# A change to a kernel

A Trainium2 kernel in raw Bass. Each change is traced through the code before it is run; then its result is given, and at the end why.

## The inputs

From the reference program:

~~~python
D_MODEL = 1024
BATCH = 1
SEQ = 512
DEPTH = 4
N_MIXERS = 4
EPS = 1e-6
CONV_WIDTH = 1024
CONV_K = 3
FOX_HEADS = 8
FOX_HEAD_DIM = 128
FOX_WIDTH = FOX_HEADS * FOX_HEAD_DIM
Q_BLOCK = 128
GDN_HEADS = 8
GDN_HEAD_DIM = 128
GDN_WIDTH = GDN_HEADS * GDN_HEAD_DIM
GDN_CONV_K = 4
GDN_CHUNK = 64
SWA_HEADS = 16
SWA_KV_HEADS = 4
SWA_GROUP = SWA_HEADS // SWA_KV_HEADS
SWA_HEAD_DIM = 64
SWA_WIDTH = SWA_HEADS * SWA_HEAD_DIM
SWA_KV_WIDTH = SWA_KV_HEADS * SWA_HEAD_DIM
WINDOW = 128
ROPE_THETA = 10000.0
N_CONV_LAYERS = (DEPTH + 3) // 4
N_FOX_LAYERS = (DEPTH + 2) // 4
N_GDN_LAYERS = (DEPTH + 1) // 4
N_SWA_LAYERS = DEPTH // 4
DEPTH_2 = 1
N_MEM = 256
SB_HEADS = 8
SB_HEAD_DIM = 64
SB_WIDTH = SB_HEADS * SB_HEAD_DIM
ML_HEADS = 4
ML_HEAD_DIM = 128
ML_WIDTH = ML_HEADS * ML_HEAD_DIM
ML_CONV = 4
ML_CHUNK = 128
XA_HEADS = 4
XA_HEAD_DIM = 128
XA_WIDTH = XA_HEADS * XA_HEAD_DIM
N_BRANCH = 3
D_FF = 2816
FF_CONV = 3
IN_TOTAL = sum(IN_SIZES)
_drawn_inputs = setup_inputs
def setup_inputs(seed=0):
    out = dict(first_inputs(seed))
    for name, value in second_inputs(seed + 1).items():
        if name != "x":
            out[name + "_2"] = value
    return out
def setup_inputs(seed=0):
    import zlib
    import numpy as np
    out = dict(_drawn_inputs(seed))
    spreads = {}
    factors = {'swa_sinks': 8.0,
     'g_mix_2': 4.313,
     'ml_conv_b_2': 64.0,
     'ml_b_i_2': 200.0,
     'ml_g_out_2': 34.358,
     'g_mem_2': 8.0,
     'xa_g_q_2': 8.0,
     'xa_g_k_2': 8.0,
     'g_ffn_2': 13.55,
     'ff_conv_b_2': 27.482}
    for name, (base, spread) in spreads.items():
        noise = np.random.default_rng([zlib.crc32(name.encode()), seed]).standard_normal(out[name].shape)
        drawn = base * np.exp(spread * noise) if base else spread * noise
        out[name] = __import__('jax').numpy.asarray(drawn.astype(out[name].dtype))
    for name, factor in factors.items():
        out[name] = (out[name] * factor).astype(out[name].dtype)
    return out
~~~

## The kernel

This version passes the check below. Parts that the changes do not touch are left out, as marked.

~~~python
from contextlib import ExitStack
import numpy as np
import concourse.bass as bass
from concourse import mybir
P = 128
T = 512
D = 1024
NT = T // P
ND = D // P
MEM = 256
FOX_H = GDN_H = 8
ML_H = XA_H = 4
# ... lines 13 to 19 left out
KU = 8
RAW, SPLIT, BANKS = 3, 3, 3
def stream():
# ... lines 23 to 40 left out
    tile("gdn_w_gates", 0, ND, 32 + GDN_H, "xw2")
    for h in range(GDN_H):
        for part in range(4):
            tile("gdn_w_in", part * GDN_H + h, ND, P, "xw2")
# ... lines 45 to 81 left out
UNITS, TILES = stream()
# ... lines 83 to 119 left out
def block_program(nc, a, out):
# ... lines 121 to 123 left out
    with ExitStack() as ctx:
# ... lines 125 to 149 left out
        ps_att = ctx.enter_context(nc.psum_tensor("ps_att", [P, 4, T], f32))
# ... lines 151 to 178 left out
        def blk(ap, i, n=1):
            return ap[:, i * P:(i + n) * P]
# ... lines 181 to 188 left out
        gdn_rows = nc.dram_tensor("gdn_rows", (2, GDN_H, T), f32, kind="Internal").ap()
# ... lines 190 to 199 left out
        gdn = dict(q=A(2, T), k=A(2, T), v=A(2, T), z=A(2, T), kb=A(T), qd=A(2, T), DT=A(T), LT=A(T), Tm=A(T), U=A(T),
                   QK=A(T), eG=A(2, T), kd=A(T), beta=A(T), g=A(T), u=A(3 + T), t=A(T), n=A(T),
                   S=A(P), cols=A(4, NT, 8), ea=A(1))
        gdn.update(be=gdn["qd"][:, 1, :], el=gdn["qd"][:, 0, :], eg=gdn["qd"][:, 1, :], r1=gdn["DT"], r2=gdn["LT"], r3=gdn["kd"], ones=gdn["QK"],
                   nwT=gdn["LT"], vn=gdn["Tm"], X=[None] + [spare[:, i, :] for i in range(6)], Uc=spare[:, 0, NT * HD:], kbg=spare[:, 6, :], vb=spare[:, 7, :])
# ... lines 205 to 218 left out
        ml.update(g=ml["t2"], ones=ml["rn"], r1=ml["den"])
# ... lines 220 to 255 left out
        def w_piece(n, k, c):
            hi, lo = w_whole(n, KU * P)
            if n in ASIDE:
                part = slice(k % 4 * P, k % 4 * P + P)
                return hi[:, k // 4, part], lo[:, k // 4, part]
            return hi[:, k * c:(k + 1) * c], lo[:, k * c:(k + 1) * c]
# ... lines 262 to 297 left out
        def _(pool):
            pool.memset(v_tmp[:, 0:P], 1.0 / D).then_inc(s("mean_set"), 1)
            for n, (w, i, k0, kc, c, _, _, _, _, t) in enumerate(UNITS):
# ... lines 301 to 303 left out
                elif ASIDE.get(n) == "gdn_w_out":
                    pool.wait_ge(s("gdn_T"), 5 * (GDN_H - 2) + 4)
                elif ASIDE.get(n) == "swa_w_out":
                    pool.wait_ge(s("sm_scores"), SCORES["swa"] + 4 * (ND - 2))
                elif n >= SPLIT:
# ... lines 309 to 311 left out
        def _(dve):
# ... lines 313 to 326 left out
            def subtract(n):
# ... lines 328 to 331 left out
                elif ASIDE.get(n) == "swa_w_out":
                    dve.wait_ge(s("sm_scores"), SCORES["swa"] + 4 * ND)
                hi, lo = w_whole(n, kc * c)
                tt(lo, w_raw(n, kc * c), hi.bitcast(f32), sub).then_inc(s("w_split"), 1)
# ... lines 336 to 349 left out
            def split(src, hi, lo, ready):
                step(dve.tensor_copy(hi, src))
                tt(lo, src, hi.bitcast(f32), sub).then_inc(s(ready), 1)
# ... lines 353 to 365 left out
            def residual(tiles, norm, beside=None, together=0):
# ... lines 367 to 372 left out
                for m in range(ND):
                    if m >= together:
                        added(m)
                    elif m != 1:
# ... lines 377 to 449 left out
            for r in range(FOX_H + 1):
# ... lines 451 to 455 left out
                if h >= 0:
                    st = F["st"]
                    dve.wait_ge(s("fox_cb"), 16 * (h + 1))
                    for i in range(NT):
# ... lines 460 to 463 left out
                        step(tt(blk(F["L"][:, i, :], i), blk(F["L"][:, i, :], i), mat("causal_add"), add))
# ... lines 465 to 541 left out
            first = gdn_tile(0, 0)
# ... lines 543 to 551 left out
            for _ in first:
# ... lines 553 to 555 left out
            for c in range(NT):
                dve.tensor_tensor_scan(blk(F["g"][R8, :], c), blk(F["ones"][R8, :], c), blk(F["r2"][R8, :], c), 0.0, mult, add).then_inc(s("gdn_cumsum"), 1)
# ... lines 558 to 570 left out
            def chunks(ap):
# ... lines 572 to 576 left out
            def gdn_decay(h):
                dve.wait_ge(s("gdn_G"), 16 * (h + 1))
                for c in range(NT):
                    stt(blk(F["DT"], c), blk(F["eG"][:, h % 2, :], c), F["cols"][:, 3, c, h:h + 1], mat("before"), add, mn).then_inc(s("gdn_diff"), 1)
                dve.wait_ge(s("gdn_diff"), NT * (h + 1))
            def gdn_head(h, fill):
# ... lines 583 to 588 left out
                if h == GDN_H - 1:
                    gdn_gate(h - 1)
                dve.wait_ge(s("gdn_tok"), 2 * h + 1)
                step(tt(chunks(F["kbg"]), chunks(ps_att[:, 1, :]), column(1, h), mult))
                tt(chunks(F["kd"]), chunks(ps_att[:, 1, :]), column(2, h), mult).then_inc(s("gdn_kd"), 1)
                dve.wait_ge(s("gdn_tok"), 2 * h + 2)
                tt(chunks(F["vb"]), chunks(ps_att[:, 2, :]), column(0, h), mult).then_inc(s("gdn_vb"), 1)
                dve.wait_ge(s("gdn_vb"), h + 1)
                if 0 < h < GDN_H - 1:
                    gdn_gate(h - 1)
                if h == GDN_H - 1:
# ... lines 600 to 605 left out
                if h == 0:
                    step(dve.memset(chunks(F["U"])[HD:, :, 0:HD], 0.0))
                U0 = chunks(F["Uc"])
                for top in (0, HD):
                    step(tt(U0[top:top + HD], chunks(F["LT"])[top:top + HD, :, top:top + HD], over_chunks(mat("pairs0_ident")[top:top + HD, 0:HD], HD), mult))
# ... lines 611 to 613 left out
                if h == GDN_H - 1:
# ... lines 615 to 617 left out
                for l in range(1, 7):
# ... lines 619 to 629 left out
                    if l < 6:
# ... lines 631 to 636 left out
                        if l == 4 and 0 < h < GDN_H - 1:
                            gdn_out_scale(h - 1)
                        if l == 1 and h == GDN_H - 1:
                            gdn_out_scale(h - 1)
                        if l == 2 and h == GDN_H - 1:
                            step(dve.tensor_copy(y_hi[:, h - 1, :], v_tmp[:]))
                        if l == 4 and h == GDN_H - 1:
# ... lines 644 to 647 left out
                for c in range(NT):
                    dve.wait_ge(s("gdn_vn"), NT * h + c + 1)
                    dve.tensor_copy(blk(F["vn"], c), blk(ps_att[:, 1, :], c)).then_inc(s("gdn_vn_out"), 1)
                    dve.wait_ge(s("gdn_vn_out"), made("gdn_vn_out"))
                    if c == 0 and 0 < h < GDN_H - 1:
# ... lines 653 to 656 left out
                            dve.tensor_copy(F["S"], ps_aux[:, 0:P]).then_inc(s("gdn_state"), 1)
# ... lines 658 to 671 left out
            for r in range(GDN_H + 1):
                done = 0 if r else 3 * ND
                def fill(n):
                    nonlocal done, pieces
                    for _ in range(n):
                        if r < GDN_H and done < 4 * ND:
                            if done % ND == ND - 1:
                                for _ in pieces:
                                    pass
                                pieces = gdn_tile(r, done // ND)
                        done += 1
                        next(pieces, None)
                if r:
                    gdn_head(r - 1, fill)
                while done < 4 * ND:
# ... lines 687 to 693 left out
            gdn_gate(GDN_H - 1)
            gdn_out_scale(GDN_H - 1)
            split(v_tmp[:], y_hi[:, GDN_H - 1, :], y_lo[:, GDN_H - 1, :], "y_ready")
# ... lines 697 to 795 left out
            for m in range(ND):
                if m >= BANKS:
                    swa_added(m)
                elif m != 1:
# ... lines 800 to 889 left out
            for r in range(ML_H + 1):
                h = r - 1
                for part in range(4):
# ... lines 893 to 925 left out
                    if r < ML_H:
# ... lines 927 to 937 left out
                        elif part == 2:
# ... lines 939 to 943 left out
                    elif part == 0:
# ... lines 945 to 1053 left out
        def _(act):
# ... lines 1055 to 1077 left out
            def square(k, m):
# ... lines 1079 to 1082 left out
                elif m > 2:
# ... lines 1084 to 1211 left out
            for c in range(NT):
                activation(blk(F["el"][R8, :], c), blk(F["g"][R8, :], c), ACT.Exp, scale=-1.0, bias=F["g"][R8, (c + 1) * P - 1:(c + 1) * P]).then_inc(s("gdn_eg"), 1)
# ... lines 1214 to 1219 left out
            def gdn_decay(h):
# ... lines 1221 to 1224 left out
                if h < GDN_H - 1:
                    act.wait_ge(s("gdn_state"), (NT - 1) * h)
                    gdn_rows_G(h + 1)
            def gdn_head(h, fill):
                gdn_decay(h)
                fill(GDN_FILL["tok"])
                if h:
                    gdn_rms(h - 1)
                fill(GDN_FILL["squares"])
                use(ACT.Silu)
                t = tile_of("gdn_w_in", 24 + h)
                act.wait_ge(bank_read(t), reads(t))
                activation(F["z"][:, h % 2, :], F["z"][:, h % 2, :], ACT.Silu).then_inc(s("z_silu"), 1)
                fill(GDN_FILL["A"])
                fill(GDN_FILL["U0"])
                act.wait_ge(s("gdn_U0T"), h + 1)
                activation(F["Tm"][:, 0:NT * HD], ps_att[:, 2, 0:NT * HD], ACT.Copy).then_inc(s("gdn_T0"), 1)
                if h < GDN_H - 1:
                    act.wait_ge(s("gdn_A"), 2 * h + 1)
                    gdn_rows_beta(h + 1)
                fill(1)
                for l in range(1, 7):
                    d = 1 << l
                    fill(1)
                    act.wait_ge(s("gdn_XU"), 6 * h + l)
                    U, Uc = F["U"].rearrange("p (c t) -> p c t", c=NT), F["Uc"].rearrange("p (c t) -> p c t", c=NT)
                    if l < 6:
                        activation(F["Uc"].rearrange("p (b two d) -> p b two d", two=2, d=d)[:, :, 1, :],
                                   ps_att[:, 3, 0:P].rearrange("p (b d) -> p b d", d=d), ACT.Copy).then_inc(s("gdn_U"), 1)
                    else:
                        activation(U[0:HD, :, HD:], ps_att[0:HD, 3, 0:NT * HD].rearrange("p (c t) -> p c t", c=NT), ACT.Copy).then_inc(s("gdn_U"), 1)
                    if l == 5:
                        act.wait_ge(s("gdn_U"), 7 * h + 5)
                        activation(U[0:HD, :, 0:HD], Uc[0:HD], ACT.Copy)
                        activation(U[HD:, :, HD:], Uc[HD:], ACT.Copy).then_inc(s("gdn_U"), 1)
                    fill(LEVEL_FILL[l])
                act.wait_ge(s("gdn_w"), h + 1)
                activation(F["nwT"], ps_att[:, 2, :], ACT.Copy, scale=-1.0).then_inc(s("gdn_nw"), 1)
                fill(1)
                for c in range(NT):
                    fill(1)
                if h < GDN_H - 1:
                    use(ACT.Exp)
                act.wait_ge(s("gdn_out"), h + 1)
                activation(sq[:, 0, :], ps_att[:, 0, :], ACT.Square).then_inc(s("gdn_osq"), 1)
# ... lines 1270 to 1276 left out
            for r in range(GDN_H + 1):
                done = 0 if r else 3 * ND
                def fill(n):
                    nonlocal done, pieces
                    for _ in range(n):
                        if r < GDN_H and done < 4 * ND:
                            if done % ND == ND - 1:
                                for _ in pieces:
                                    pass
                                pieces = gdn_tile(r, done // ND)
                        done += 1
                        next(pieces, None)
                if r:
                    gdn_head(r - 1, fill)
                while done < 4 * ND:
# ... lines 1292 to 1296 left out
            gdn_rms(GDN_H - 1)
            act.wait_ge(s("mem_in"), 16)
            for m in range(4):
                act.activation(mem_sq[:, m * T:(m + 1) * T], memx[:, 2 * m:2 * m + 2, :].rearrange("p a b -> p (a b)"), ACT.Square).then_inc(s("mem_sq"), 1)
            for m in range(ND):
                act.activation(memv[0][:, m, :], memx[:, m, :], ACT.Copy, scale=col("g_mem_2", m)).then_inc(s("mem_hi"), 1)
            norm([tile_of("gdn_w_out", m) for m in range(ND)])
            F = swa
            for kt in range(2):
                act.wait_ge(s("swa_k"), kt + 1)
                for g in range(2):
                    for to in (0, HD):
                        last = activation(F["k"][to:to + HD, 2 * kt + g, :], F["z"][g * HD:(g + 1) * HD, 1 + kt, :], ACT.Copy)
                last.then_inc(s("swa_kdup"), 1)
            for vt in range(2):
                act.wait_ge(s("v_turned"), VT["swa"] + vt + 1)
                activation(F["v"][:, vt, :], ps_aux[:], ACT.Copy).then_inc(s("swa_v"), 1)
            def swa_raw(j):
                t = tile_of("swa_w_in", j)
                act.wait_ge(s("swa_qcos"), j + 1)
                half = HD // 2
                for to in range(0, P, half):
                    last = activation(F["qr"][to:to + half, :], ps_lin[to ^ half:(to ^ half) + half, t % BANKS, :], ACT.Copy, scale=1.0 if to & half else -1.0)
                last.then_inc(bank_read(t), 1)
            def swa_silu(j):
                use(ACT.Silu)
                act.wait_ge(bank_read(tile_of("swa_w_in", 12 + j)), reads(tile_of("swa_w_in", 12 + j)))
                activation(F["z"][:, j % 3, :], F["z"][:, j % 3, :], ACT.Silu).then_inc(s("z_silu"), 1)
            def swa_turned(j):
                if j:
                    act.wait_ge(s("sm_out"), 8 + j)
                for half in range(2):
                    for pairs in range(2):
                        act.wait_ge(s("sm_turned"), SCORES["swa"] + 2 * (2 * j + half) + pairs + 1)
                        b0, nb = (0, 3) if pairs == 0 else (3, 4)
                        activation(F["PT"][:, half, b0:b0 + nb, :].rearrange("p b c -> p (b c)"), ps_att[:, 2 * half + pairs, 0:nb * P], ACT.Copy).then_inc(s("swa_pt"), 1)
            swa_raw(0)
            swa_silu(0)
            for j in range(ND):
                use(ACT.Exp)
                for half in range(2):
                    n, L, st = 2 * j + half, F["L"][2 * half + j % 2], F["st"][:, 4 * half:4 * half + 4, :]
                    act.wait_ge(s("sm_max"), SM["swa"] + n + 1)
                    activation(L[:, 0, P:], L[:, 0, P:], ACT.Exp, bias=st[:, 0, 0:1], accum_out=st[:, 1, 0:1])
# ... lines 1341 to 1350 stand in the diff
                for i in range(1, NT):
                    last = activation(L[:, i, :], L[:, i, :], ACT.Copy, scale=st[:, 3, i:i + 1])
                last.then_inc(s("swa_p1"), 1)
                if j < ND - 1:
                    swa_silu(j + 1)
            swa_turned(ND - 1)
            act.wait_ge(s("swa_pt"), 4 * ND)
            for m in range(ND):
                t = tile_of("swa_w_out", m)
                act.wait_ge(bank_read(t), reads(t))
                if m == 0:
                    act.wait_ge(s("ss_done"), 4)
                if m > 2:
                    act.wait_ge(s("sq_added"), 3 * (ND - 1) + 2 * (m - 2))
                at = 1 + m % 2 if m else 0
                activation(sq[:, at, :], x[:, m, :], ACT.Square).then_inc(s("sq_ready"), 1)
                activation(sq2[:, at, :], x[:, m, :], ACT.Square, scale=col("final_norm_w", m)).then_inc(s("sq_ready"), 1)
            use(ACT.Exp)
            act.wait_ge(s("sq_added"), 5 * (ND - 1))
            act.wait_ge(s("ss_done"), 5)
            step(activation(sq2[:, 1, :], ps_aux[:], ACT.Ln, bias=EPS))
            activation(sq2[:, 2, :], sq2[:, 1, :], ACT.Exp, scale=-1.0).then_inc(s("final_root"), 1)
            activation(rstd_final[:], sq2[:, 1, :], ACT.Exp, scale=-0.5).then_inc(s("rstd_ready"), 1)
            act.wait_ge(s("rstd_ready"), made("rstd_ready"))
            act.wait_ge(s("mix_mean"), 1)
            root(sq2[:, 1, :], sq2[:, 0, :], "rstd_ready")
            norm_no[0] += 2
            act.wait_ge(bank_read(tile_of("w_mem_kv_2", XA_H - 1)), reads(tile_of("w_mem_kv_2", XA_H - 1)))
            activation(sq[:, 0:2, :].rearrange("p a b -> p (a b)"), mem_k.rearrange("p a b -> p (a b)"), ACT.Square).then_inc(s("xa_ksq"), 1)
            F = ml
            R4 = slice(0, 4)
            act.wait_ge(s("softplus_in"), 3)
            step(activation(F["em"][R4, :], F["r1"][R4, :], ACT.Abs))
            step(activation(F["em"][R4, :], F["em"][R4, :], ACT.Exp, scale=-1.0))
            activation(F["em"][R4, :], F["em"][R4, :], ACT.Ln, bias=1.0).then_inc(s("softplus_out"), 1)
            act.wait_ge(s("softplus_out"), made("softplus_out"))
            for g in range(2):
                act.wait_ge(s("xa_kss"), g + 1)
                root(F["ST"][:, g * T:(g + 1) * T], ps_att[:, g, :], "xa_krn")
            def ml_row(i, h):
                act.dma_start(F[("M", "em")[i]], ml_rows[i, h].partition_broadcast(P)).then_inc(s(("ml_M", "ml_m")[i]), 16)
            act.wait_ge(s("rows_ready"), 3)
# ... lines 1393 to 1469 left out
                sb_logs(2 * j + 1)
                sb_weights(2 * j)
                if j == SB_H // 2 - 1:
                    act.wait_ge(s("sb_o"), j)
                    xa_square(0)
                    xa_square(1)
                sb_weights(2 * j + 1)
            F = xa
            def xa_root(h):
                act.wait_ge(s("xa_qss"), h + 1)
                if h:
                    act.wait_ge(s("xa_q"), h)
                root(F["n"], ps_aux[:], "xa_qrn")
            def gate(n):
                act.wait_ge(bank_read(tile_of("w_gate", n)), reads(tile_of("w_gate", n)))
                activation(mg["sg"][:, n % 2, :], mg["sg"][:, n % 2, :], ACT.Tanh, scale=0.5).then_inc(s("gate_tanh"), 1)
            xa_square(2)
            xa_root(0)
            xa_square(XA_H - 1)
            for h in range(XA_H):
                st = F["st"]
                if h < XA_H - 1:
                    xa_root(h + 1)
                act.wait_ge(s("sm_max"), SM["xa"] + h + 1)
                for i in range(NT):
                    last = activation(F["L"][:, i, :], ps_att[:, i // 2, (i % 2) * MEM:(i % 2 + 1) * MEM], ACT.Exp, scale=XA_HD ** -0.5, bias=st[:, 0, i:i + 1], accum_out=st[:, 1, i:i + 1])
                last.then_inc(s("sm_exp"), 1)
                gate(2 * h)
                gate(2 * h + 1)
            for n in range(2 * XA_H, 3 * ND):
                gate(n)
            norm([tile_of("w_o_2", m) for m in range(ND)])
            for c in range(NF):
                act.wait_ge(s("ff_gate"), c + 1)
                activation(ff["s"][:, c % 2, :], ff["tg"][:, c % 2, :], ACT.Silu).then_inc(s("ff_silu"), 1)
                act.wait_ge(s("ff_silu"), made("ff_silu"))
        @block.tensor
        def _(pe):
            waited = {}
            def need(name, n):
                if n > waited.get(name, 0):
                    pe.wait_ge(s(name), n)
                    waited[name] = n
            at = [0, 0]
            y_layer = {"conv_w_out": 0, "fox_w_out": 1, "gdn_w_out": 2, "swa_w_out": 3}
            def project(chunks):
                for _ in range(chunks):
                    n, k = at
                    weight, i, k0, kc, c, operand, tokens, first, last, t = UNITS[n]
                    bank, kk = t % BANKS, k0 + k
                    if k == 0:
                        need("w_split", n + 1)
                        if first and t >= BANKS:
                            need(f"evacuated{bank}", reads(t - BANKS))
                    if operand.startswith("xw"):
                        need("xw_ready", ND * int(operand[2:]) + kk + 1)
                        hi, lo = xw_hi[:, kk, :], xw_lo[:, kk, :]
                    elif operand == "mem":
                        need("mem_ready", kk + 1)
                        hi, lo = (z[:, (kk % 2) * MEM:(kk % 2 + 1) * MEM] for z in y_at(8 + kk // 2))
                    else:
                        base = {"w_ml_out_2": 4, "w_xa_out_2": 8}.get(operand, 0)
                        ready = {"w_sb_out_2": ("sb_y", kk + 1), "w_ml_out_2": ("ml_y", kk + 1), "w_xa_out_2": ("xa_y", kk + 1),
                                 "merged": ("merged", kk + 1), "u": ("u_ready", kk + 1)}.get(operand)
                        need(*(ready or ("y_ready", ND * y_layer[weight] + kk + 1)))
                        hi, lo = u_at(kk) if operand == "u" else y_at(base + kk)
                    wh, wl = w_piece(n, k, c)
                    o = ps_lin[0:c, bank, 0:tokens]
                    pe.matmul(o, wh, hi, start=first and k == 0, stop=False)
                    pe.matmul(o, wh, lo, start=False, stop=False)
                    ins = pe.matmul(o, wl, hi, start=False, stop=last and k == kc - 1)
                    if k == kc - 1:
                        ins.then_inc(s("unit_done"), 1)
                    at[:] = (n, k + 1) if k < kc - 1 else (n + 1, 0)
            def three_one(k, j):
                n = at[0] + j
                weight, i, _, kc, c, operand, tokens, first, last, t = UNITS[n]
                if k == 0:
                    need("w_split", n + 1)
                    need(f"evacuated{t % BANKS}", reads(t - BANKS))
                need("y_ready", ND * y_layer[weight] + k + 1)
                wh, wl = w_hi[:, n % SPLIT, k * c:(k + 1) * c], w_lo[:, n % SPLIT, k * c:(k + 1) * c]
                o = ps_lin[0:c, t % BANKS, 0:tokens]
                pe.matmul(o, wh, y_hi[:, k, :], start=k == 0, stop=False)
                pe.matmul(o, wh, y_lo[:, k, :], start=False, stop=False)
                ins = pe.matmul(o, wl, y_hi[:, k, :], start=False, stop=k == kc - 1)
                if k == kc - 1:
                    ins.then_inc(s("unit_done"), 1)
            def three(k0, k1):
                for k in range(k0, k1):
                    for j in range(BANKS):
                        three_one(k, j)
                if k1 == ND:
                    at[:] = (at[0] + BANKS, 0)
            def tile(n=1):
                for _ in range(n):
                    t = UNITS[at[0]][9]
                    while at[0] < len(UNITS) and UNITS[at[0]][9] == t:
                        project(1)
            aux_reader = [("rstd_ready", 1)]
            def aux(reader, n):
                last, aux_reader[0] = aux_reader[0], (reader, n)
                return s(last[0]), last[1]
            def mm(o, l, r, start=True, stop=True):
                return pe.matmul(o, l, r, start=start, stop=stop)
            def mm_last(o, l, r, start=True, stop=True):
                n = r.shape[1] - P
                mm(o[:, 0:n], l, r[:, 0:n], start, False)
                return mm(o[:, n:], l, r[:, n:], False, stop)
            def tr(o, i, n=P):
                return pe.transpose(o, i, mat("ident")[0:n, 0:n])
            def sum_squares(k):
                pe.wait_ge(*aux("rstd_ready", k + 1))
                pe.wait_ge(s("sq_added"), (ND - 1) * k)
                mm_last(ps_aux[:], mat("mean_d"), sq[:, 0, :]).then_inc(s("ss_done"), 1)
# ... lines 1585 to 1589 left out
            def first_tile(t, k):
                need("w_split", t + 1)
                need("xw_ready", k + 1)
                wh, wl = w_hi[:, t, k * P:(k + 1) * P], w_lo[:, t, k * P:(k + 1) * P]
                pe.matmul(ps_lin[:, t, :], wh, xw_hi[:, k, :], start=k == 0, stop=False)
                pe.matmul(ps_lin[:, t, :], wh, xw_lo[:, k, :], start=False, stop=False)
# ... lines 1596 to 1612 left out
            for r in range(FOX_H + 1):
# ... lines 1614 to 1617 left out
                if h >= 0:
# ... lines 1619 to 1622 left out
                    for i in range(NT):
                        (mm_last if i == NT - 1 else mm)(ps_att[:, i, 0:(i + 1) * P], blk(F["q"][:, b, :], i), F["k"][:, b, 0:(i + 1) * P]).then_inc(s("sm_scores"), 1)
# ... lines 1625 to 1628 left out
                if h >= 0:
                    pe.wait_ge(bank_read(tile_of("fox_w_in", 16 + h)), reads(tile_of("fox_w_in", 16 + h)))
                    pe.wait_ge(*aux("v_out", h + 1))
                    for i in range(NT):
                        last = tr(blk(ps_aux, i), blk(F["v"][:, b, :], i))
                        if i == NT - 1:
                            last.then_inc(s("v_turned"), 1)
                if r < FOX_H:
                    tile()
                else:
                    three(1, 4)
                if h >= 0:
                    pe.wait_ge(s("fox_scored"), NT * (h + 1))
                    for j in range(NT):
                        for i in range(j, NT):
                            pe.wait_ge(s("sm_p"), NT * h + i + 1)
                            last = tr(blk(ps_att[:, j, :], i), blk(F["L"][:, i, :], j))
                            if i == NT - 1:
                                last.then_inc(s("sm_turned"), 1)
                if r < FOX_H:
                    tile()
                else:
                    three(4, 5)
                if h >= 0:
                    pe.wait_ge(*aux("head_out", h + 1))
                    for j in range(NT):
                        pe.wait_ge(s("fox_pt_act" if j % 2 else "fox_pt_dve"), 2 * h + j // 2 + 1)
                        last = mm(ps_aux[:, j * P:], F["vt"][:, j, :], F["PT"][:, j, j * P:], j == 0, j == NT - 1)
                        if j == NT - 1:
                            last.then_inc(s("sm_out"), 1)
            three(5, ND)
            tile(ND - BANKS)
            tile()
            sum_squares(2)
            F = gdn
            def gdn_columns():
                pe.wait_ge(s("rows_ready"), 2)
                pe.wait_ge(*aux("columns", 1))
                for i, name in enumerate(("beta", "be", "el", "r2")):
                    for c in range(NT):
                        last = tr(ps_aux[:, (i * NT + c) * 8:(i * NT + c + 1) * 8], blk(F[name][0:8, :], c), n=8)
                        if i == 3 and c == NT - 1:
                            last.then_inc(s("rows_turned"), 1)
            def gdn_tile(r, part):
                if part in (1, 2):
                    pe.wait_ge(s("gdn_sq"), 2 * r + part)
                    pe.wait_ge(*aux("gdn_rn", 2 * r + part))
                    mm_last(ps_aux[:], mat("ones"), sq[:, 1, :]).then_inc(s("gdn_ss"), 1)
            def four(o, l, r, start=True, stop=True):
                for c in range(NT):
                    last = mm(blk(o, c), l(c), r(c), start, stop)
                return last
            def gdn_head(h, fill):
                q_, k_, v_ = (F[n][:, h % 2, :] for n in "qkv")
                X, Y, Z, V = (ps_att[:, i, :] for i in range(4))
                B = lambda name: (lambda c: blk(F[name], c))
                fill(1)
                pe.wait_ge(s("gdn_vn_out"), NT * h)
                pe.wait_ge(s("gdn_qk"), 2 * h + 2)
                for c in range(NT):
                    last = tr(blk(Y, c), blk(k_, c))
                last.then_inc(s("gdn_tok"), 1)
                fill(GDN_FILL["tok"] - 1)
                pe.wait_ge(s("gdn_nw"), h)
                pe.wait_ge(s("gdn_silu"), 3 * h + 3)
                for c in range(NT):
                    last = tr(blk(Z, c), blk(v_, c))
                last.then_inc(s("gdn_tok"), 1)
                if h:
                    gdn_squares(h - 1)
                fill(GDN_FILL["squares"])
                fill(GDN_FILL["A"])
                pe.wait_ge(s("gdn_kb"), h + 1)
                pe.wait_ge(s("gdn_osq"), h)
                pe.wait_ge(s("gdn_o"), h)
                four(X, lambda c: blk(k_, c), B("kb")).then_inc(s("gdn_A"), 1)
                pe.wait_ge(s("gdn_kd"), h + 1)
                four(Y, lambda c: blk(k_, c), lambda c: blk(q_, c)).then_inc(s("gdn_A"), 1)
                fill(GDN_FILL["U0"])
                pe.wait_ge(s("gdn_vb"), h + 1)
                pe.wait_ge(s("gdn_U0"), h + 1)
                for c in range(NT):
                    for top in (0, HD):
                        rows = slice(top, top + HD)
                        last = mm(Z[rows, c * HD:(c + 1) * HD], F["Uc"][rows, c * HD:(c + 1) * HD], mat("ident")[rows, rows])
                last.then_inc(s("gdn_U0T"), 1)
                fill(1)
                for l in range(1, 7):
                    d = 1 << l
                    n = HD // 2 if l < 5 else HD
                    tiles = [(c, slice(b, b + n), b, b % HD) for c in range(NT) for b in range(0, P, n)]
                    half = lambda ap, at, i: ap[:, at:at + HD].rearrange("p (b two d) -> p b two d", two=2, d=d)[:, :, i, :]
                    to = lambda ap, c: ap[:, c * HD // 2:(c + 1) * HD // 2].rearrange("p (b d) -> p b d", d=d)
                    if l == 1:
                        pe.wait_ge(s("gdn_T0"), h + 1)
                    else:
                        pe.wait_ge(s("gdn_T"), 5 * h + l - 1)
                    if l < 6:
                        for c, rows, b, off in tiles:
                            last = mm(to(Z[rows], c), F["LT"][rows, c * P + b:c * P + b + n], half(F["Tm"][rows], c * HD, 0))
                    else:
                        for c in range(NT):
                            last = mm(Z[HD:, c * HD:(c + 1) * HD], F["LT"][0:HD, c * P + HD:(c + 1) * P], F["Tm"][0:HD, c * HD:(c + 1) * HD])
                    last.then_inc(s("gdn_XT"), 1)
                    fill(1)
                    if l == 1:
                        pe.wait_ge(s("gdn_QK"), h + 1)
                    else:
                        pe.wait_ge(s("gdn_U"), 7 * h + l - 1)
                    pe.wait_ge(s("gdn_X"), 6 * h + l)
                    if l < 6:
                        for c, rows, b, off in tiles:
                            last = mm(to(Y[rows], c), F["Uc"][rows, c * HD + off:c * HD + off + n], half(F["X"][l][rows], c * HD, 0))
                        last.then_inc(s("gdn_TX"), 1)
                        for c, rows, b, off in tiles:
                            last = mm(to(V[rows], c), F["X"][l][rows, c * HD + off:c * HD + off + n], half(F["Uc"][rows], c * HD, 1))
                    else:
                        for c in range(NT):
                            last = mm(V[0:HD, c * HD:(c + 1) * HD], F["X"][l][HD:, c * HD:(c + 1) * HD], F["Uc"][HD:, c * HD:(c + 1) * HD])
                    last.then_inc(s("gdn_XU"), 1)
                    fill(LEVEL_FILL[l])
                pe.wait_ge(s("gdn_U"), 7 * h + 7)
                mm(blk(Y, 0), blk(F["U"], 0), blk(F["vb"], 0)).then_inc(s("gdn_vn"), 1)
                four(Z, B("kbg"), B("U")).then_inc(s("gdn_w"), 1)
                fill(1)
                for c in range(NT):
                    if c:
                        pe.wait_ge(s("gdn_nw"), h + 1)
# ... lines 1757 to 1763 stand in the diff
                        pe.wait_ge(*aux("gdn_state", (NT - 1) * h + c + 1))
                        mm(ps_aux[:, 0:P], blk(F["kd"], c), blk(F["vn"], c)).then_inc(s("gdn_S"), 1)
                    last = mm(blk(X, c), blk(F["vn"], c), blk(F["QK"], c), not c, True)
# ... lines 1767 to 1773 stand in the diff
                pe.wait_ge(s("gdn_osq"), h + 1)
                mm_last(ps_aux[:], mat("mean_h"), sq[:, 0, :]).then_inc(s("gdn_oss"), 1)
            for r in range(GDN_H + 1):
                done = [0]
                def fill(n, r=r, done=done):
                    for _ in range(n):
                        if r < GDN_H and done[0] < 4 * ND:
                            project(1)
                            if done[0] % ND == ND - 1:
                                gdn_tile(r, done[0] // ND)
                        if r == GDN_H and done[0] in LAST_PIECE:
                            three_one(*LAST_PIECE[done[0]])
                        done[0] += 1
                if r:
                    gdn_head(r - 1, fill)
                else:
                    fill(4 * ND)
                    gdn_columns()
                fill(max(0, 4 * ND - done[0]))
            three_one(5, 0)
            three_one(5, 1)
            gdn_squares(GDN_H - 1)
            three_one(5, 2)
            three(6, ND)
            tile(ND - 2 - BANKS)
            pe.wait_ge(*aux("rstd_mem", 1))
            pe.wait_ge(s("mem_sq"), 4)
            for m in range(ND):
                last = mm(ps_aux[:, 0:MEM], mat("mean_d"), mem_sq[:, m * MEM:(m + 1) * MEM], m == 0, m == ND - 1)
            last.then_inc(s("mem_ss"), 1)
            tile(3)
            sum_squares(3)
            tile()
            F = swa
            tile(2)
            for vt in range(2):
                pe.wait_ge(bank_read(tile_of("swa_w_in", 10 + vt)), reads(tile_of("swa_w_in", 10 + vt)))
                pe.wait_ge(*aux("swa_v", vt + 1))
                for i in range(NT):
                    last = tr(blk(ps_aux, i), blk(F["q"], i))
                    if i == NT - 1:
                        last.then_inc(s("v_turned"), 1)
                tile()
            def swa_scores(j):
                pe.wait_ge(s("swa_q"), j + 1)
                if j:
                    pe.wait_ge(s("swa_pt"), 4 * (j - 1))
                else:
                    pe.wait_ge(s("swa_kdup"), 2)
                    pe.wait_ge(s("gdn_o"), GDN_H)
                    pe.wait_ge(s("gdn_nw"), GDN_H)
                for i in range(NT):
                    lo = max(0, i - 1)
                    for half in range(2):
                        d = slice(half * HD, (half + 1) * HD)
                        last = mm(ps_att[:, 2 * half + i // 2, SWA_BASE[i]:SWA_BASE[i] + (i + 1 - lo) * P],
                                  blk(F["q"][d, :], i), F["k"][d, j // 2, lo * P:(i + 1) * P])
                        if i % 2:
                            last.then_inc(s("sm_scores"), 1)
            def swa_turn(j, more):
# ... lines 1834 to 1846 left out
            def swa_pv(j):
                pe.wait_ge(*aux("head_out", j + 9))
                pe.wait_ge(s("swa_pt"), 4 * (j + 1))
                for i in range(NT):
                    blocks = (i - 1, i) if i else (0,)
                    for k, b in enumerate(blocks):
                        piece = 0 if i == 0 else 2 * i - 1 + (b == i)
                        kv = b * P + j // 2 % 2 * HD
                        for half in range(2):
                            last = mm(ps_aux[half * HD:(half + 1) * HD, i * P:(i + 1) * P], F["v"][:, j // 4, kv:kv + HD], F["PT"][:, half, piece, :],
# ... lines 1857 to 1882 left out
            mm(ps_aux[:], mat("mean_d"), sq[:, 0, :]).then_inc(s("ss_done"), 1)
# ... lines 1884 to 1888 left out
            for g in range(2):
                mm(ps_att[:, g, :], mat("mean_h"), sq[:, g, :]).then_inc(s("xa_kss"), 1)
            pe.wait_ge(bank_read(tile_of("w_mem_kv_2", 2 * XA_H - 1)), reads(tile_of("w_mem_kv_2", 2 * XA_H - 1)))
            pe.wait_ge(bank_read(tile_of("w_mem_kv_2", 2 * XA_H - 2)), reads(tile_of("w_mem_kv_2", 2 * XA_H - 2)))
            for i in range(2 * XA_H):
                last = tr(blk(ps_att[:, 2 + i // 4, :], i % 4), blk(mem_v[:, i // 2, :], i % 2))
# ... lines 1895 to 1899 left out
            for j in range(NT):
                last = tr(ps_aux[:, j * 4:(j + 1) * 4], blk(F["g"][0:4, :], j), n=4)
                if j == NT - 1:
                    last.then_inc(s("rows_turned"), 1)
            def sb_scores(j):
                pe.wait_ge(bank_read(tile_of("w_sb", j)), reads(tile_of("w_sb", j)))
                pe.wait_ge(bank_read(tile_of("w_sb", 4 + j)), reads(tile_of("w_sb", 4 + j)))
                for b in (0, 1, 3, 2):
                    for half in range(2):
# ... lines 1909 to 1914 left out
                        ins = mm(o, blk(sbk["k"][d, j % 2, :], b), sbk["q"][d, j % 2, b * P:])
                        if b != 1:
                            ins.then_inc(s("sb_z"), 1)
            for r in range(ML_H + 1):
                h = r - 1
                b = h % 2
                for part in range(4):
                    if h >= 0:
                        if part == 0:
# ... lines 1924 to 1928 left out
                            for j in range(NT):
                                mm(ps_att[:, j, j * P:], blk(F["k"][:, b, :], j), F["q"][:, b, j * P:]).then_inc(s("ml_scores"), 1)
                        if part == 1:
                            pe.wait_ge(bank_read(tile_of("w_ml", 2 * ML_H + h)), reads(tile_of("w_ml", 2 * ML_H + h)))
                            pe.wait_ge(*aux("v_out", FOX_H + h + 1))
                            for j in range(NT):
                                last = tr(blk(ps_aux, j), blk(F["v"], j))
                                if j == NT - 1:
                                    last.then_inc(s("v_turned"), 1)
                        if part == 2:
                            pe.wait_ge(s("v_out"), FOX_H + h + 1)
                            pe.wait_ge(s("ml_st"), NT * (h + 1))
                            for j in range(NT):
                                mm(ps_att[:, 0, j * P:], F["vt"][:, j, :], F["ST"][:, OFF[j]:OFF[j] + T - j * P], j == 0, j == NT - 1)
                            for j in range(NT):
                                last = mm(ps_att[:, 1, j * P:], mat("ones"), F["ST"][:, OFF[j]:OFF[j] + T - j * P], j == 0, j == NT - 1)
# ... lines 1945 to 1956 left out
            def sb_sums(n):
# ... lines 1958 to 1963 left out
                for at, b in enumerate((3, 2, 1, 0)):
                    if n % 2:
                        pe.wait_ge(s("sb_logw"), NT * (n - 1) + at + 1)
                    last = mm(ps_att[:, b, b * P:], mat("neg_lower_incl"), sp[:, OFF[b]:OFF[b] + T - b * P], True, not later[b])
                    if b < 2:
                        pe.wait_ge(s("sb_sp"), 7 * n + NT + (1, 3)[b == 0])
                    for i, (k, sums) in enumerate(later[b]):
                        last = mm(ps_att[:, b, k * P:k * P + sums.shape[1]], mat("neg_ones"), sums, False, i == len(later[b]) - 1)
                    last.then_inc(s("sb_after"), 1)
            def sb_pv(j):
                pe.wait_ge(s("sb_W"), 2 * NT * (j + 1))
                pe.wait_ge(*aux("head_out", j + 17))
                for b in range(NT):
                    for half in range(2):
                        d = slice(half * HD, (half + 1) * HD)
                        last = mm(ps_aux[d, b * P:], sbk["vt"][j % 2][:, b, d], sbk["W"][(2 * j + half) % 4][:, OFF[b]:OFF[b] + T - b * P], b == 0, b == NT - 1)
                last.then_inc(s("sb_o"), 1)
            def sb_turn(j):
                pe.wait_ge(bank_read(tile_of("w_sb", 8 + j)), reads(tile_of("w_sb", 8 + j)))
                pe.wait_ge(*aux("sb_v", j + 1))
                for i in range(NT):
                    last = tr(blk(ps_aux, i), blk(F["v"], i))
# ... lines 1986 to 2009 left out
            for h in range(XA_H):
                pe.wait_ge(s("xa_q"), h + 1)
                for i in range(NT):
                    last = mm(ps_att[:, i // 2, (i % 2) * MEM:(i % 2 + 1) * MEM], blk(F["q"][:, h, :], i), mem_k[:, h, :])
# ... lines 2014 to 2020 left out
                for b in range(2):
                    for i in range(NT):
                        last = tr(blk(ps_att[:, 2 + b, :], i), F["L"][:, i, b * P:(b + 1) * P])
# ... lines 2024 to 2027 left out
                for b in range(2):
                    last = (mm_last if b else mm)(ps_aux[:], blk(mem_v[:, h, :], b), F["PT"][:, b, :], not b, bool(b))
# ... lines 2030 to 2034 left out
            while at[0] < len(UNITS):
                project(1)
# ... lines 2037 to 2073 left out
~~~

## The check

Each version is built for the chip and then run in the instruction-level simulator with its race detector on. The run must end, and the outputs must be finite and agree with the reference within bounds. A version can fail by a data race, a semaphore race, a deadlock, NaN or inf, wrong values, a read of memory that it has not written, or a refusal by the build. The simulator fills memory that was never written with NaN and refuses most reads of bytes that still belong to an earlier tile. The race detector takes semaphore waits and drains, with what follows from them, as order. Queue order serves between TensorE's matmuls and transposes, except in the row-tile case below; on another engine it does not order a compute instruction's write after an earlier compute instruction's read, whatever the distance. It also counts as data races, when nothing orders them, two engines on one PSUM bank and 32-partition quadrant, reads included; two matmuls from different row tiles of one tiling mode into one bank and quadrant; and two Pool instructions in which different Q7 cores both read or both write the same 16 partitions, the cores being counted from each operand's start partition. A wait on an engine's compute instruction covers its earlier compute instructions. Most reads of SBUF or PSUM bytes last written under another tensor's name are refused, padding included.

## Change 1, to the kernel above

~~~diff
--- before.py
+++ after.py
@@ -1341,10 +1341,10 @@
                     for i in range(1, NT):
                         activation(L[:, i, :], L[:, i, :], ACT.Exp, bias=st[:, 0, i:i + 1], accum_out=st[:, 1, i:i + 1])
                     activation(st[:, 2, :], st[:, 0, :], ACT.Exp, bias=sinks[:, n:n + 1]).then_inc(s("sm_exp"), 1)
+                if j:
+                    swa_turned(j - 1)
                 if j < ND - 1:
                     swa_raw(j + 1)
-                if j:
-                    swa_turned(j - 1)
                 L, st = F["L"][2 + j % 2], F["st"][:, 4:8, :]
                 act.wait_ge(s("swa_recip"), 2 * j + 2)
                 activation(L[:, 0, P:], L[:, 0, P:], ACT.Copy, scale=st[:, 3, 0:1])
@@ -1757,7 +1757,9 @@
                         pe.wait_ge(s("gdn_state"), (NT - 1) * h + c)
                         mm(blk(Y, c), blk(F["nwT"], c), F["S"], False, True).then_inc(s("gdn_vn"), 1)
                         mm(blk(X, c), F["S"], blk(F["qd"][:, h % 2, :], c), True, False)
-                    if c == NT - 1:
+                    if c < NT - 1:
+                        mm(blk(Y, c + 1), blk(F["U"], c + 1), blk(F["vb"], c + 1), True, False)
+                    else:
                         fill(1)
                     pe.wait_ge(s("gdn_vn_out"), NT * h + c + 1)
                     if c < NT - 1:
@@ -1767,7 +1769,6 @@
                     if c == NT - 1:
                         last.then_inc(s("gdn_out"), 1)
                     else:
-                        mm(blk(Y, c + 1), blk(F["U"], c + 1), blk(F["vb"], c + 1), True, False)
                         fill(1)
             def gdn_squares(h):
                 pe.wait_ge(*aux("gdn_rno", h + 1))
~~~

### Trace

1. Hunk by hunk, in order.
   - ACT loop over j of the swa layer: `swa_turned(j - 1)` now stands before `swa_raw(j + 1)`. It touches `ps_att`, `F["PT"]`, `F["qr"]`, `ps_lin`, and the semaphores `sm_turned`, `swa_pt`, `sm_out`, `swa_qcos` and `bank_read(t)`.
   - PE `gdn_head`, first place: `mm(blk(Y, c + 1), blk(F["U"], c + 1), blk(F["vb"], c + 1), True, False)` now stands before `pe.wait_ge(s("gdn_vn_out"), NT * h + c + 1)`, for c = 0, 1, 2. `fill(1)` at c = 3 stays.
   - PE `gdn_head`, second place: the same matmul is removed from after the wait and the X matmul. Y is `ps_att[:, 1, :]`.

2. ACT reorder, data side. `swa_raw` reads `ps_lin` and writes `F["qr"]`. `swa_turned` reads `ps_att` and writes `F["PT"]`. The operands are disjoint and each keeps its own wait: `swa_qcos` >= j+2 for raw(j+1), and `sm_out` >= 7+j for turned(j-1) when j >= 2. Increments and counts are unchanged. At j=0 there is no turned call, and at j=7 no raw call, so those two trips keep their order.

3. ACT reorder, progress side. Can `swa_turned(j - 1)` wait for something that needs `swa_raw(j + 1)`? Take j=1. turned(0) waits for `sm_turned` at SCORES["swa"]+1 to +4, which come from `swa_turn(0, ...)`. raw(2) supplies the third q through `F["qr"]`, and a `bank_read` increment. `swa_scores(1)` waits for `swa_q` >= 2, which rests on raw(1), already issued at j=0. `swa_scores(2)` needs `swa_q` >= 3 and so raw(2), but it also needs `swa_pt` >= 4, which is turned(0). If PE turns 0 before it scores 2, these two form no cycle. The body of `swa_turn` and the DVE loop are left out. A cycle through a projection tile that waits for raw's bank, or through DVE, can be neither shown nor excluded.

4. GDN hunk, memory layout. `ps_att` is `[P, 4, T]` f32 with T = 512, so one index is 512 * 4 = 2048 bytes, exactly one PSUM bank. All four blocks of Y therefore share bank 1 of that tensor, and each covers 128 partitions, hence all four quadrants. Does another engine read Y in this stretch? DVE does:
   `dve.wait_ge(s("gdn_vn"), NT * h + c + 1)` followed by `dve.tensor_copy(blk(F["vn"], c), blk(ps_att[:, 1, :], c)).then_inc(s("gdn_vn_out"), 1)`.

5. First trip, h=0, c=0. `mm(blk(Y, 0), ...)` raises `gdn_vn` to 1 and releases the DVE copy of Y columns 0..127. PE goes on with `four(Z, ...)`, `fill(1)`, the c=0 `fill(1)` if c were last (it is not), and then the moved matmul into Y columns 128..255. The wait for `gdn_vn_out` >= 1 comes only after it. Could `fill(1)` order the two? `project` waits on `w_split`, `evacuated`, `xw_ready` or similar. Those might happen to cover the copy at c=0, so this trip alone is not decisive.

6. Middle trip, h=0, c=1. PE waits `gdn_nw` >= 1 and `gdn_state` >= 1, and the latter follows the c=0 copy at best. `mm(blk(Y, 1), ..., F["S"], False, True)` sets `gdn_vn` to 2, so DVE starts copying columns 128..255. PE issues `mm(blk(X, 1), F["S"], ...)` into bank 0, then immediately the moved matmul into Y columns 256..383. No wait at all stands between the increment to 2 and this write. `gdn_vn_out` >= 2 is waited for one line later. c=2 repeats this with `gdn_vn` 3 and columns 384..511. At c=3 there is no moved Y write.

7. Do disjoint columns excuse it? The Trainium skill's PSUM page says that a TensorE write and a VectorE read of one bank and quadrant at the same time collide even at disjoint columns, and that guarding must go by bank and quadrant. The check counts that pair as a race. In the old placement, the `gdn_vn_out` wait stood ahead of the write at every c and closed the pair. Now nothing does.

8. Values in the moved matmul. `F["U"]` was waited for through `gdn_U` >= 7h+7, and `F["vb"]` through `gdn_vb` >= h+1. Its `start` flag clears the bank's written bits, but block c's accumulation into Y is already finished, and block c+1's later matmul with start False adds onto freshly set bits. Arithmetic order stays right, so the defect is the bank conflict and not the accumulation.

9. Weighing. The c=1 pair lacks order on every schedule and recurs for each head. The GDN layer runs before the swa reorder of step 3, so an unseen cycle there would be met later. Forecast: a data race on PSUM bank `ps_att[:, 1, :]` between the moved PE matmul and the DVE copy to `F["vn"]`.

Verdict before the run: it fails with a data race (chance of passing: 3 in 100).

### Result

The version failed with a data race.

~~~text
PsumBankConflict: PSUM bank conflict (core 0): DVE READ(ps_att) and the earlier PE WRITE(ps_att) both use PSUM bank 4, partitions 0-31, and nothing orders them: the earlier instruction is PE instruction #2630 and engine DVE is only synchronized with PE instructions through #2622.
Prior Instruction I-11943 :  PE Matmult out=[dt.float32@ps_att_set+640:[[2048, 128], [1, 128]]] in=[dt.float32@spare_set+3712:[[4096, 128], [1, 128]], dt.float32@arena_set+7296:[[13072, 128], [1, 128]]] start_tensor_calc=True stop_tensor_calc=False tile_size=(128, 128) tile_position=(0, 0) 
Current Instruction I-3142 : DVE TensorCopy wait:S[gdn_vn]>=1 out=[dt.float32@arena_set+6656:[[13072, 128], [1, 128]]] in=[dt.float32@ps_att_set+512:[[2048, 128], [1, 128]]]  update:S[gdn_vn_out]++1
~~~

## Trying a fix

Steps 4 to 7 found this pair; the message shows it at c=0, which step 5 left open. `ps_att_set+640` is the moved write, `+512` the copy released by `gdn_vn` >= 1. #2630 needs the `gdn_vn_out` wait first, so the matmul goes directly behind it.

~~~diff
--- before.py
+++ after.py
@@ -1758,10 +1758,9 @@
                         mm(blk(Y, c), blk(F["nwT"], c), F["S"], False, True).then_inc(s("gdn_vn"), 1)
                         mm(blk(X, c), F["S"], blk(F["qd"][:, h % 2, :], c), True, False)
-                    if c < NT - 1:
-                        mm(blk(Y, c + 1), blk(F["U"], c + 1), blk(F["vb"], c + 1), True, False)
-                    else:
+                    if c == NT - 1:
                         fill(1)
                     pe.wait_ge(s("gdn_vn_out"), NT * h + c + 1)
                     if c < NT - 1:
+                        mm(blk(Y, c + 1), blk(F["U"], c + 1), blk(F["vb"], c + 1), True, False)
                         pe.wait_ge(*aux("gdn_state", (NT - 1) * h + c + 1))
                         mm(ps_aux[:, 0:P], blk(F["kd"], c), blk(F["vn"], c)).then_inc(s("gdn_S"), 1)
~~~

`gdn_vn_out` >= NT * h + c + 1 covers the copy of block c, and the next copy waits for a later `gdn_vn`, so no DVE read overlaps the write. The matmul still stands ahead of the state and X matmuls, and no count changes. The remaining risk is the ACT reorder: `swa_turned(j - 1)` ahead of `swa_raw(j + 1)` may close a cycle through the left-out body of `swa_turn` or the DVE loop. A pass is more likely than not. Chance of passing: 77 in 100.

The patched version passed the check.

The run confirms that the `gdn_vn_out` wait closes the bank conflict, and the ACT reorder passed beside it, though no run tested either hunk alone; the patched version was not run on a chip. It is a cure, with no added wait. It gives up the overlap of the moved matmul with the DVE copy, but keeps it ahead of the `gdn_S` matmul and of the X matmul that reads `F["vn"]`.

## Why change 1 failed

The deciding rule is in the check and in the Trainium skill's PSUM page: two engines must be ordered by bank and quadrant, even at disjoint columns. Before the change, `pe.wait_ge(s("gdn_vn_out"), NT * h + c + 1)` stood ahead of each such write. By that page a chip would be exposed too: overlapping accesses raise PSUM_COLLISION, and colliding reads mostly return wrong data. Whether they overlap in time here was not run.

The trace in hindsight. Steps 4 to 7 decided it, and they hold.

Step 5 held c=0 back as "not decisive", because waits inside `fill(1)` might cover the copy, and Step 9 rested on c=1. The run stopped at c=0, so those waits gave no cover there; by the printed lines the c=1 pair is unordered too, though the failing run stopped before it.

Step 3 left the swa reorder open, since `swa_turn` and the DVE loop are left out. The patched version keeps that reorder and ran to the end, so no cycle arises from it in this kernel.

To carry over. When a TensorE write is moved ahead of a wait on another engine's read, compare PSUM banks and quadrants rather than columns, and look for another wait that covers the read between the increment that releases it and the moved write.
